# A change to a kernel

A Trainium2 kernel in raw Bass. Each change is traced through the code before it is run; then its result is given, and at the end why.

## The inputs

From the reference program:

~~~python
D_MODEL = 1024
BATCH = 1
SEQ = 256
DEPTH = 2
CHUNK = 64
N_MIXERS = 3
ALPHA = (2.0 * DEPTH) ** 0.25
BETA = (8.0 * DEPTH) ** -0.25
LN_EPS = 1e-5
RMS_EPS = 1e-6
SC_WIDTH = 3
MLA_HEADS = 8
QK_NOPE = 128
QK_ROPE = 64
V_HEAD = 128
Q_LORA = 3 * D_MODEL // 8
KV_LORA = D_MODEL // 4
ROPE_THETA = 10000.0
Q_BLOCK = 128
CONF_WIDTH = 31
D_FF = 4 * D_MODEL
N_A = len(range(0, DEPTH, N_MIXERS))
N_B = len(range(1, DEPTH, N_MIXERS))
N_C = len(range(2, DEPTH, N_MIXERS))
DEPTH_2 = 1
LEFT_CHUNKS = 8
BAND = LEFT_CHUNKS + 1
EPS = 1e-5
D_FF_2 = 2816
SSD_HEADS = 16
SSD_HEAD_DIM = 64
SSD_INNER = SSD_HEADS * SSD_HEAD_DIM
SSD_GROUPS = 2
SSD_STATE = 128
CONV_WIDTH = 4
CONV_DIM = SSD_INNER + 2 * SSD_GROUPS * SSD_STATE
ATT_HEADS = 8
ATT_HEAD_DIM = 64
ATT_INNER = ATT_HEADS * ATT_HEAD_DIM
MAX_REL = 256
MIX_WIDTH = SSD_INNER + ATT_INNER
PROJ_DIM = SSD_INNER + CONV_DIM + SSD_HEADS + 3 * ATT_INNER
_drawn_inputs = setup_inputs
def setup_inputs(seed=0):
    out = dict(first_inputs(seed))
    for name, value in second_inputs(seed + 1).items():
        if name != "x":
            out[name + "_2"] = value
    return out
def setup_inputs(seed=0):
    import zlib
    import numpy as np
    out = dict(_drawn_inputs(seed))
    spreads = {}
    factors = {'mla_g_q': 8.0,
     'mla_g_kv': 8.0,
     'ffn1_norm_2': 5.394,
     'mix_norm_2': 2.936,
     'conv_b_2': 15.315,
     'ssd_norm_2': 27.529,
     'rel_bias_2': 26.563,
     'ffn2_norm_2': 23.028,
     'final_norm_2': 22.773,
     'd_skip_2': 46.108}
    for name, (base, spread) in spreads.items():
        noise = np.random.default_rng([zlib.crc32(name.encode()), seed]).standard_normal(out[name].shape)
        drawn = base * np.exp(spread * noise) if base else spread * noise
        out[name] = __import__('jax').numpy.asarray(drawn.astype(out[name].dtype))
    for name, factor in factors.items():
        out[name] = (out[name] * factor).astype(out[name].dtype)
    return out
~~~

## The kernel

This version passes the check below. Parts that the changes do not touch are left out, as marked.

~~~python
from contextlib import ExitStack
import numpy as np
import concourse.bass as bass
from concourse import mybir
F32 = mybir.dt.float32
F32R = mybir.dt.float32r
BF16 = mybir.dt.bfloat16
ACT = mybir.ActivationFunctionType
ALU = mybir.AluOpType
AX_X = mybir.AxisListType.X
P = 128
TOKENS = 256
# ... lines 13 to 18 left out
RING = 4
# ... lines 20 to 65 left out
def two_blocks(nc, t, consts, out):
# ... lines 67 to 78 left out
    S_MLA = S_FF[0] + N_FF
# ... lines 80 to 86 left out
    DQ, KV, UQ, UK, UV, WO = S_MLA, S_MLA + 2, S_MLA + 4, S_MLA + 8, S_MLA + 9, S_MLA + 10
# ... lines 88 to 93 left out
    for m in range(UQ, UQ + 4):
# ... lines 95 to 104 left out
    with ExitStack() as ctx:
# ... lines 106 to 142 left out
        acc = ctx.enter_context(nc.psum_tensor("acc", [P, 4, HALF], F32))
# ... lines 144 to 147 left out
        after = cst[:, C_AFTER:C_AFTER + P]
# ... lines 149 to 202 left out
        act_step, dve_step, pool_step = sem("act_step"), sem("dve_step"), sem("pool_step")
# ... lines 204 to 217 left out
        mla = Sems("mla", "rows latent_ps sumsq rstd latent turned t_hi t_lo pe pe_lo qk_out swapped rotated k_ps values")
# ... lines 219 to 264 left out
        def _(sp):
# ... lines 266 to 356 left out
            for j in range(4):
                place_free(UQ + j)
                dst = raw3(UQ + j, KQ, UQ_COLS)
                for h in range(2):
                    load(UQ + j, dst[:, :, h * NOPE:(h + 1) * NOPE], w[:, :, 2 * j + h, 0:NOPE])
                    r0 = 2 * NOPE + h * ROPE
                    load(UQ + j, dst[:, :, r0:r0 + ROPE], w[:, :, 2 * j + h, NOPE:])
            for m, name in ((UK, "mla_w_uk"), (UV, "mla_w_uv")):
# ... lines 365 to 506 left out
        def _(act):
# ... lines 508 to 705 left out
                    n = s + 3 + j
                    act.wait_ge(slab_used, off + (n + 3))
                    small_out(tmp_a, 0)
                    rounded(n + 2 + RING)
                    act.wait_ge(q["summed"], 2 * c + (2 * before + 3))
                    gate()
                def c_par(j):
                    return j // 3 % 2
                with act.Fori(0, GLU_PASSES) as it:
                    for j in range(0, 12, 3):
                        rounded = lambda m: round_slab_at(m, 12 * it)
                        chunk(12 * it, 4 * it + j // 3, j, rounded)
                        next_gate(12 * it, 4 * it + j // 3, j, rounded)
                n = s + N_SG - 6
                act.wait_ge(slab_used, n + 1)
                small_out(tmp_b, 2)
                round_slab(n + RING)
                act.wait_ge(q["hidden"], before + SG_CHUNKS - 2)
                hidden_hi(hh[:, CT:2 * CT, :])
                act.wait_ge(slab_used, n + 2)
                small_out(tmp_a, 0)
                round_slab(n + 1 + RING)
                act.wait_ge(q["summed"], 2 * (before + SG_CHUNKS - 1) - 1)
                gate()
                act.wait_ge(slab_used, n + 3)
                small_out(tmp_b, 2)
                act.wait_ge(q["hidden"], before + SG_CHUNKS - 1)
                end_hidden_hi()
                round_slab(n + 2 + RING)
            operand_hi(1, [0])
            round_slab(S_FF[0] + 2)
            operand_hi(1, [1])
            mlp_part(0, 1)
            round_slab(S_MLA + 1)
            operand_hi(2, [0])
            round_slab(S_MLA + 2)
            round_slab(S_MLA + 3)
            operand_hi(2, [1])
            def latent_hi(g, k, n):
                act.wait_ge(mla["turned"], g + 1)
                copy(latent_parts[g][0][:, k:k + n, :],
                     latent_bank[g][:, 0:n * TOKENS].rearrange("p (k n) -> p k n", k=n)).then_inc(mla["t_hi"], 1)
            act.wait_ge(slab_used, DQ + 2)
            for tile in range(TILES):
                nc.scalar.activation((tmp_a, tmp_b)[tile][:, 0:Q_LORA],
                                     acc[:, 2 * tile, 0:Q_LORA], ACT.Square, scale=float(Q_LORA) ** -0.5,
                                     accum_out=sumsq[:, tile:tile + 1]).then_inc(mla["sumsq"], 1)
            round_slab(DQ + RING)
            round_slab(DQ + 1 + RING)
            for tile in range(TILES):
                if tile:
                    latent_hi(0, 0, 2)
                    latent_hi(1, 2, 1)
                act.wait_ge(mla["latent_ps"], 1 + tile)
                nc.scalar.activation((tmp_c, tmp_d)[tile][:, 0:KV_LORA], acc[:, 2 * tile + 1, 0:KV_LORA], ACT.Square,
                                     scale=float(KV_LORA) ** -0.5, accum_out=sumsq[:, 2 + tile:3 + tile])\
                    .then_inc(mla["sumsq"], 1)
            act.wait_ge(slab_used, KV + 2)
            copy(pe_raw[:, 0, :], up[3][:, 0:TOKENS]).then_inc(mla["pe"], 1)
            act.wait_ge(const_landed, 64)
            copy(swap_r[:, :], swap).then_inc(mla["pe"], 1)
            def unrotated_hi(r):
                act.wait_ge(mla["pe"], 2 * r + 2)
                if r:
                    act.wait_ge(mla["swapped"], r)
                    act.wait_ge(mla["pe_lo"], r)
                copy(pe_hi, pe_raw[:, r % 2, :]).then_inc(mla["pe"], 1)
            unrotated_hi(0)
            round_slab(KV + RING)
            round_slab(KV + 1 + RING)
            latent_hi(2, KQ, 2)
            for j in range(4):
                act.wait_ge(slab_used, UQ + j + 1)
                if j:
                    act.wait_ge(mla["rotated"], j + 1)
                copy(pe_raw[:, (j + 1) % 2, :], up[2 + j % 2][:, 0:TOKENS], scale=-QK_SCALE).then_inc(mla["pe"], 1)
                copy(q_nope[:, 2 * j:2 * j + 2, :], up[j % 2][:, :].rearrange("p (h n) -> p h n", h=2), scale=-QK_SCALE)\
                    .then_inc(mla["qk_out"], 1)
                if j < 3:
                    unrotated_hi(j + 1)
# ... lines 786 to 794 stand in the diff
                else:
                    act.wait_ge(slab_used, UK + 1)
                copy(k_nope[:, 2 * j:2 * j + 2, :], up[j][:, :].rearrange("p (h n) -> p h n", h=2))\
                    .then_inc(mla["qk_out"], 1)
            def attention(i, scale, maxima, prob, s_tile, t_bank, o_hi, o_tiles):
                q = att[i]
                def exps(h):
                    act.wait_ge(q["negmax"], maxima * (h + 1))
                    if h >= 2:
                        act.wait_ge(q["turned"], h - 1)
                    S = s_tile(h)
                    nc.scalar.activation(prob[:, h % 2, 0:P], S[:, 0:P], ACT.Exp, scale=scale,
                                         bias=head_max[:, 1, h, 0:1], accum_out=head_sum[:, 0, h, 0:1])\
                        .then_inc(q["probs"], 1)
                    nc.scalar.activation(prob[:, h % 2, P:384], S[:, P:384], ACT.Exp, scale=scale,
                                         bias=head_max[:, 1, h, 1:2], accum_out=head_sum[:, 0, h, 1:2])\
                        .then_inc(q["probs"], 1)
                def turned_out(g):
                    act.wait_ge(q["turned"], g + 1)
                    if g >= 2:
                        act.wait_ge(q["o_ps"], g - 1)
                    copy(prob_t[:, g % 2, :], t_bank[:, 0:384]).then_inc(q["t_out"], 1)
                def output(g):
                    act.wait_ge(q["o_ps"], g + 1)
                    dst, src = o_tiles(g)
# ... lines 820 to 825 stand in the diff
                    copy(rope_keys[half], k_rot[half, i, :]).then_inc(mla["t_hi"], 1)
                for half, i in rope_high:
                    copy(rope_key_rest[1 - i][half], k_rot[half, 1 - i, :]).then_inc(mla["t_hi"], 1)
            exps_a, turned_a, output_a = attention(0, -1.0, 2, prob_a, lambda h: up[h % 2], up[2],
                                                   lambda d: xh[d[0], d[1], :], mla_out)
            for h in range(HEADS + 3):
                if h >= 3:
                    output_a(h - 3)
                if h < HEADS:
                    exps_a(h)
                if h == 1:
                    rope_parts_hi()
                if 1 <= h <= HEADS:
                    turned_a(h - 1)
                if h == 1:
                    act.wait_ge(slab_used, UV + 1)
                    copy(v_a[:, 0, :].rearrange("p (h n) -> p h n", h=2), acc[:, 0:2, :]).then_inc(mla["values"], 1)
                if 2 <= h <= 5:
                    act.wait_ge(mla["values"], TILES)
                    seed(h - 2, (norm[2]["tok"], 2 * TILES), ALPHA)
                if h in (6, 7):
                    round_slab((UK, UV)[h - 6] + RING)
                if h == 9:
                    round_slab(WO + RING)
            round_slab(WO + 1 + RING)
            operand_hi(3, [0])
            round_slab(S_FF[1] + 2)
            operand_hi(3, [1])
            mlp_part(1, 3)
            prepare_sqrt()
            round_slab(S_SG[0] + 1)
            mean_squares(4, [0])
            first_part(4, 0, RMS_EPS)
            mean_squares(4, [1])
            deviation(4, 0)
            operand_hi(4, [0])
            round_slab(S_SG[0] + 2)
            mean_squares(4, [2])
            first_part(4, 1, RMS_EPS)
            mean_squares(4, [3])
            deviation(4, 1)
            operand_hi(4, [1])
            glu_part(0, 4)
            acc_squares(5, S_HY - 1, (0, 1))
            keep_residual(0)
            keep_residual(1)
            round_slab(S_HY + 1)
            operand_hi(5, [0])
            round_slab(S_HY + 2)
            for n in (2, 3):
                acc_squares(5, S_HY - 1, [n])
                keep_residual(n)
            round_slab(S_HY + 3)
            operand_hi(5, [1])
            for tile in range(TILES):
                act.wait_ge(slab_used, HV + 3)
                copy(v_b[:, tile, 0:VDT // 2], acc[:, 2 * tile, 0:VDT // 2]).then_inc(hy["v_out"], 1)
            round_slab(HV + RING)
            round_slab(HV + 1 + RING)
            act.wait_ge(hy["dt_abs"], 1)
            nc.scalar.activation(dt_work[:, 2, :], dt_work[:, 1, :], ACT.Exp).then_inc(hy["dt_exp"], 1)
            act.wait_ge(hy["rows"], 64)
            nc.scalar.activation(dt_work[:, 9, 0:SSD_HEADS], a_row, ACT.Exp).then_inc(hy["dt_exp"], 1)
            round_slab(HV + 2 + RING)
            def conv_out(j):
                act.wait_ge(hy["conv"], j + 1)
                dst = xs_t[:, CT * j:CT * j + CT, :] if j < 4 else bc_t[:, CT * (j - 4):CT * (j - 4) + CT, :]
                nc.scalar.activation(dst, (tmp_a, tmp_b)[j % 2][:, :].rearrange("p (f n) -> p f n", f=CT), ACT.Silu)\
                    .then_inc(hy["xbc"], 1)
            for j in range(6):
                act.wait_ge(slab_used, HX + j + 1)
                cy = (tmp_a, tmp_b)[j % 2]
                if j >= 2:
                    act.wait_ge(hy["xbc"], j - 1)
                for f in range(CT):
                    ft = CT * j + f
                    nc.scalar.activation(
                        cy[:, f * TOKENS:(f + 1) * TOKENS], up[j % 4][:, f * TOKENS:(f + 1) * TOKENS], ACT.Identity,
                        scale=cols[:, ROW_XBC + (XBC_TAPS - 1) * XT + ft:][:, 0:1],
                        bias=cols[:, ROW_XBC_B + ft:][:, 0:1]).then_inc(hy["tap0"], 1)
# ... lines 906 to 998 left out
        def _(dve):
# ... lines 1000 to 1007 left out
            def split_slab(m):
                if m >= N_SLABS:
                    return
                dve.wait_ge(hi_done, m + 1)
                w = width[m]
                rest(weight_lo[:, m % RING, 0:w], raw[:, m % RING, 0:w], weight_hi[:, m % RING, 0:w])\
                    .then_inc(lo_done, 1)
# ... lines 1015 to 1191 left out
                    dve.wait_ge(q["summed"], 2 * c)
                    vec.tensor_tensor(tmp_d[:, :], tmp_b[:, :], tmp_c[:, :], ALU.mult).then_inc(q["hidden"], 1)
                first_chunks(2 + i, s, CT, True, q["chunk"])
                summed(2 * before + 1, 0, tmp_a)
                split_slab(s + 6)
                def chunk(c, j, split):
                    n = s + 3 + j
                    par = (j // 3 + 1) % 2
                    summed(2 * c + (2 * before + 2), 2, tmp_b)
                    gated(c + (before + 1))
                    split(n + RING)
                    dve.wait_ge(q["hidden_hi"], c + (before + 1))
                    hidden_lo(par, tmp_d).then_inc(q["chunk"], 1)
                def next_gate(c, j, split):
                    n = s + 3 + j
                    split(n + 1 + RING)
                    summed(2 * c + (2 * before + 3), 0, tmp_a)
                    split(n + 2 + RING)
                with dve.Fori(0, GLU_PASSES) as it:
                    for j in range(0, 12, 3):
                        split = lambda m: split_slab_at(m, 12 * it)
                        chunk(4 * it + j // 3, j, split)
                        next_gate(4 * it + j // 3, j, split)
                n, c = s + N_SG - 6, before + SG_CHUNKS - 2
                chunk(SG_CHUNKS - 3, 12 * GLU_PASSES, split_slab)
                summed(2 * c + 1, 0, tmp_a)
                split_slab(n + 1 + RING)
                summed(2 * c + 2, 2, tmp_b)
                gated(c + 1)
                dve.wait_ge(q["hidden_hi"], c + 1)
                end_rest(tmp_d).then_inc(q["chunk"], 1)
                split_slab(n + 2 + RING)
            mlp_part(0)
            def slab_and_low_rows(m, b):
                split_slab(m)
                operand_lo(b, [0])
            layer_norm(2, S_MLA - 1, 32, "tok", lambda: slab_and_low_rows(S_MLA + 1, 2))
            operand_lo(2, [1])
            split_slab(S_MLA + 2)
            split_slab(S_MLA + 3)
            dve.wait_ge(mla["rows"], 32)
            dve.wait_ge(mla["rstd"], 1)
            for tile in range(TILES):
                vec.scalar_tensor_tensor(latent_q[:, tile, :], acc[:, 2 * tile, 0:Q_LORA], rstd[:, tile:tile + 1], g_q,
                                         ALU.mult, ALU.mult).then_inc(mla["latent"], 1)
            split_slab(DQ + RING)
            split_slab(DQ + 1 + RING)
            def rotate(r, parts):
                dve.wait_ge(mla["swapped"], r + 1)
                if r >= 1:
                    dve.wait_ge(mla["rotated"], r + 1)
                vec.tensor_tensor(tmp_c[:, 0:TOKENS], pe_raw[:, r % 2, :], cos, ALU.mult)
                then(vec.tensor_tensor(tmp_d[:, 0:TOKENS], acc[:, 3, 0:TOKENS], sin, ALU.mult))
                for dst, half in parts:
                    vec.tensor_tensor(dst, tmp_c[half, 0:TOKENS], tmp_d[half, 0:TOKENS], ALU.add).then_inc(mla["rotated"], 1)
            def latent_rest(g, k, n):
                high, low = latent_parts[g]
                dve.wait_ge(mla["t_hi"], g + 1)
                rest(low[:, k:k + n, :], latent_bank[g][:, 0:n * TOKENS].rearrange("p (k n) -> p k n", k=n),
                     high[:, k:k + n, :]).then_inc(mla["t_lo"], 1)
            latent_rest(0, 0, 2)
            latent_rest(1, 2, 1)
            for tile in range(TILES):
                dve.wait_ge(mla["rstd"], 2 + tile)
                vec.scalar_tensor_tensor(latent_kv[:, tile, :], acc[:, 2 * tile + 1, 0:KV_LORA],
                                         rstd[:, 2 + tile:3 + tile], g_kv, ALU.mult, ALU.mult)\
                    .then_inc(mla["latent"], 1)
            def unrotated_lo(r):
                dve.wait_ge(mla["pe"], pe_high(r))
                if r:
                    dve.wait_ge(mla["swapped"], r)
                rest(pe_lo, pe_raw[:, r % 2, :], pe_hi).then_inc(mla["pe_lo"], 1)
            unrotated_lo(0)
            split_slab(KV + RING)
            split_slab(KV + 1 + RING)
            latent_rest(2, KQ, 2)
            rotate(0, [(k_rot[c, i, :], c) for i, c in enumerate((slice(0, ROPE), slice(ROPE, P)))])
            unrotated_lo(1)
            for j in range(4):
                if j < 2:
# ... lines 1272 to 1281 stand in the diff
                        .then_inc(att[0]["negmax"], 1)
            def biased(h, S):
                if h >= 2:
                    dve.wait_ge(att[1]["turned"], h - 1)
                else:
                    dve.wait_ge(hy["bias_ready"], 1)
                for n, (a, b) in enumerate(((0, P), (P, 384))):
                    ins = vec.tensor_tensor_reduce(prob_b[:, h % 2, a:b], S[:, a:b], hankel[:, h, 0:b - a][:, ::-1], 1.0, MASKED,
                                                   ALU.add, ALU.max, head_max[:, 0, h, n:n + 1])
                then(ins)
                vec.tensor_scalar(head_max[:, 1, h, :], head_max[:, 0, h, :], -1.0, None, ALU.mult)\
                    .then_inc(att[1]["negmax"], 1)
            def attention(i, prob, s_bank, row_max, o_part, o_lo, o_hi):
                q = att[i]
                def scaled(g):
                    dve.wait_ge(q["probs"], 2 * g + 2)
                    then(vec.reciprocal(head_sum[:, 1, g, :], head_sum[:, 0, g, :]))
                    for a, b, n in ((0, P, 0), (P, 384, 1)):
                        vec.tensor_scalar(prob[:, g % 2, a:b], prob[:, g % 2, a:b], head_sum[:, 1, g, n:n + 1], None,
                                          ALU.mult).then_inc(q["normed"], 1)
                def maxima(h):
                    dve.wait_ge(q["scores"], h + 1)
                    row_max(h, s_bank[h % 2])
                def output(g):
                    dve.wait_ge(q["o_hi"], g + 1)
                    dst, src = o_part(g)
                    rest(o_lo(dst), src, o_hi(dst)).then_inc(q["o_lo"], 1)
                return scaled, maxima, output
            def rope_parts_lo():
                for (half, i), (other, _) in zip(rope_high, rope_high[::-1]):
                    dve.wait_ge(mla["t_hi"], 4 + i)
                    rest(hh[other, :, i * P:(i + 1) * P], q_rot[half, :, late_queries], hh[half, :, i * P:(i + 1) * P])\
                        .then_inc(mla["t_lo"], 1)
                for half, i in rope_high:
                    dve.wait_ge(mla["t_hi"], 6 + i)
                    rest(rope_key_rest[i][half], k_rot[half, i, :], rope_keys[half]).then_inc(mla["t_lo"], 1)
            scaled_a, maxima_a, output_a = attention(0, prob_a, up[0:2], smallest, mla_out, lambda d: xl[d[0], d[1], :],
                                                     lambda d: xh[d[0], d[1], :])
            for h in range(HEADS + 3):
                if h == 1 or 3 <= h <= HEADS:
                    scaled_a(h - 1)
                if h < HEADS:
                    maxima_a(h)
                if h == 1:
                    scaled_a(1)
                if h >= 3:
                    output_a(h - 3)
                if h == 1:
# ... lines 1330 to 1337 stand in the diff
            operand_lo(3, [1])
            mlp_part(1)
            def second_slab_and_rows():
                split_slab(S_SG[0] + 1)
                rms_root(4, 0)
                rms_norm(4, gain2[:, :], (2, 4), 48, [0])
            layer_norm(4, S_SG[0] - 1, 48, "resid", second_slab_and_rows, roots=(1, 3))
            operand_lo(4, [0])
            rms_root(4, 1)
            rms_norm(4, gain2[:, :], (2, 4), 48, [1])
            operand_lo(4, [1])
            glu_part(0)
            rms_norm(5, gain[:, :], (1, 2), 16, [0], of_acc=True)
            split_slab(HV + 1)
            operand_lo(5, [0])
            split_slab(HV + 2)
            rms_norm(5, gain[:, :], (1, 2), 16, [1], of_acc=True)
            split_slab(HV + 3)
            operand_lo(5, [1])
            dve.wait_ge(slab_used, HV + 3)
            for tile in range(TILES):
                vec.tensor_copy(v_b[:, tile, VDT // 2:], acc[:, 2 * tile + 1, 0:ATT_INNER - VDT // 2])\
                    .then_inc(hy["v_out"], 1)
            split_slab(HV + RING)
            split_slab(HV + 1 + RING)
            x_dt, neg_abs, e_dt, z_dt, z2_dt, series, dt, _, adt, exp_a = [dt_work[:, i, :] for i in range(10)]
            minus_adt = z_dt
            dve.wait_ge(hy["rows"], 64)
            for tile in range(TILES):
                sl = slice(tile * SSD_HEADS, (tile + 1) * SSD_HEADS)
                ins = vec.tensor_tensor(x_dt[:, sl], acc[:, 2 * tile + 1, VDT // 2 - SSD_HEADS:VDT // 2], dtb_row, ALU.add)
            then(ins)
            then(vec.tensor_scalar(neg_abs, x_dt, -1.0, None, ALU.mult))
            vec.tensor_tensor(neg_abs, neg_abs, x_dt, ALU.min).then_inc(hy["dt_abs"], 1)
            split_slab(HV + 2 + RING)
            dve.wait_ge(hy["dt_exp"], 2)
            then(vec.tensor_scalar(z_dt, e_dt, 2.0, None, ALU.add))
            then(vec.reciprocal(z_dt, z_dt))
            then(vec.tensor_tensor(z_dt, z_dt, e_dt, ALU.mult))
            then(vec.tensor_tensor(z2_dt, z_dt, z_dt, ALU.mult))
            then(vec.tensor_scalar(series, z2_dt, 1.0 / 19, None, ALU.mult))
            for k in (17, 15, 13, 11, 9, 7, 5, 3):
                then(vec.scalar_tensor_tensor(series, series, 1.0 / k, z2_dt, ALU.add, ALU.mult))
            then(vec.scalar_tensor_tensor(series, series, 1.0, z_dt, ALU.add, ALU.mult))
            then(vec.tensor_scalar(dt, x_dt, 0.0, None, ALU.max))
            then(vec.scalar_tensor_tensor(dt, series, 2.0, dt, ALU.mult, ALU.add))
            for tile in range(TILES):
                sl = slice(tile * SSD_HEADS, (tile + 1) * SSD_HEADS)
                ins = vec.tensor_tensor(minus_adt[:, sl], dt[:, sl], exp_a[:, 0:SSD_HEADS], ALU.mult)
            then(ins)
            vec.tensor_scalar(adt, minus_adt, -1.0, None, ALU.mult).then_inc(hy["adt"], 1)
            for j in range(6):
                cy, ps = (tmp_a, tmp_b)[j % 2], up[j % 4]
                dve.wait_ge(hy["tap0"], CT * (j + 1))
                for back in (1, 2, 3):
                    for f in range(CT):
                        o = f * TOKENS
                        row = ROW_XBC + (XBC_TAPS - 1 - back) * XT + CT * j + f
                        ins = vec.scalar_tensor_tensor(
                            cy[:, o + back:o + TOKENS], ps[:, o:o + TOKENS - back], cols[:, row:row + 1],
                            cy[:, o + back:o + TOKENS], ALU.mult, ALU.add)
                    if back < 3:
                        then(ins)
                ins.then_inc(hy["conv"], 1)
                split_slab(HX + j + RING)
                if j == 4:
                    dve.wait_ge(hy["cum_ps"], 1)
                    for tile, c in enumerate((64, 48)):
                        vec.tensor_copy(dt_work[:, 4, tile * SSD_HEADS:(tile + 1) * SSD_HEADS], acc[:, 2, c:c + SSD_HEADS])\
                            .then_inc(hy["cum_out"], 1)
                    vec.tensor_copy(rows[0:TILES * SSD_HEADS, :], acc[0:TILES * SSD_HEADS, 2, P:2 * P])\
                        .then_inc(hy["cum_rows"], 1)
            dve.wait_ge(hy["cum_out"], TILES)
            split_slab(HQK + RING)
            def dt_rows(tile):
                for h in range(2):
                    g = 2 * tile + h
                    dve.wait_ge(hy["xs_out"], g + 1)
                    hd = tile * SSD_HEADS + 8 * h
                    vec.tensor_tensor(heads(xdt[:, tile, h * HALF:(h + 1) * HALF]), heads(acc[:, g, :]),
# ... lines 1418 to 1524 left out
        def _(pe):
# ... lines 1526 to 1725 left out
                weights(m)
                pe.wait_ge(q["chunk"], before + FF_CHUNKS - 3)
                down_product(m, *hidden(0), CT)
                weights(m + 1)
                wide_product(m + 1, 2)
                last_products(b, CT, [(m + 2 + n, *rows, lambda c=before + FF_CHUNKS - 2 + n: pe.wait_ge(q["chunk"], c))
                                      for n, rows in enumerate((hidden(1), hidden(0), end_hidden()))], at, turn)
            def glu_part(i, b, src, at=None, turn=None):
                s, q, before, sums = S_SG[i], glu, i * (SG_CHUNKS + 1), 2 * i * (SG_CHUNKS - 1)
                first_chunks(2 + i, b - 1, src, s, CT, (q["chunk"], before + 2))
                def up_and_down(off, c, m, par):
                    weights(m, off)
                    pe.wait_ge(q["chunk"], c + (before + 2))
                    wide_product(m, 2)
                    weights(m + 1, off)
                    down_product(m + 1, *hidden(par), CT)
                def next_gate(off, c, m):
                    weights(m + 2, off)
                    pe.wait_ge(q["summed"], 2 * c + (sums + 1))
                    wide_product(m + 2, 0)
                with pe.Fori(0, GLU_PASSES) as it:
                    for j in range(4):
                        up_and_down(12 * it, 4 * it + j, s + 3 + 3 * j, j % 2)
                        next_gate(12 * it, 4 * it + j, s + 3 + 3 * j)
                m, c = s + N_SG - 6, SG_CHUNKS - 3
                weights(m)
                pe.wait_ge(q["chunk"], c + (before + 2))
                wide_product(m, 2)
                weights(m + 1)
                pe.wait_ge(q["summed"], 2 * c + (sums + 1))
                wide_product(m + 1, 0)
                weights(m + 2)
                pe.wait_ge(q["summed"], 2 * c + (sums + 2))
                wide_product(m + 2, 2)
                last_products(b, CT, [(m + 3 + n, *rows, lambda c=before + SG_CHUNKS - 1 + n: pe.wait_ge(q["chunk"], c))
                                      for n, rows in enumerate((hidden(0), hidden(1), end_hidden()))], at, turn)
            mlp_part(0, 2, x_tok, (2, 0, 0), lambda: turn_tile(2, x_tok, 0))
            def token_product(m, dst, n, step, k_tiles, x_tile, first, last, tiles=range(TILES)):
                for tile in tiles:
                    for k in range(k_tiles):
                        c = k * step
                        cut = slice(tile * P, (tile + 1) * P)
                        ins = token_block([dst(tile)], xh[:, x_tile + k, cut], xl[:, x_tile + k, cut],
                                          [weight_hi[:, m % RING, c:c + n]], [weight_lo[:, m % RING, c:c + n]],
                                          first and k == 0, last and k == k_tiles - 1)
                return ins
            def key_latent(j, tile):
                return token_product(KV + j, lambda t: acc[:, 2 * t + 1, 0:KV_LORA], KV_LORA, KV_COLS, 4, 4 * j,
                                     j == 0, j == 1, [tile])
            fresh_product(2, DQ, BY_FOUR, [acc[:, 0, 0:Q_LORA]], Q_LORA, 0, lambda: turn_tile(2, x_tok, 1), 4)
            fresh_product(2, DQ, BY_FOUR, [acc[:, 2, 0:Q_LORA]], Q_LORA, 1)
            def turn_latent(g):
                pe.wait_ge(mla["latent"], TILES if g < 2 else 2 * TILES)
                blocks = (((0, 0), (0, 1), (1, 0), (1, 1)), ((2, 0), (2, 1)), ((0, 0), (0, 1), (1, 0), (1, 1)))[g]
                src = latent_kv if g == 2 else latent_q
                for n, (k, tile) in enumerate(blocks):
                    ins = nc.tensor.transpose(latent_bank[g][:, n * P:(n + 1) * P], src[:, tile, k * P:(k + 1) * P], ident)
                ins.then_inc(mla["turned"], 1)
            for tile in range(TILES):
                for j in range(2):
                    weights(KV + j)
                    if tile and j:
                        turn_latent(0)
                        turn_latent(1)
                    ins = key_latent(j, tile)
                ins.then_inc(mla["latent_ps"], 1)
            for j in range(2):
                up_block(up[3][:, 0:TOKENS], KV + j, KV_LORA, KV_COLS, 4, 4 * j, 0, j == 0, j == 1)\
                    .then_inc(slab_used, 1)
            def partner(r):
                pe.wait_ge(mla["pe"], pe_high(r))
                if r:
                    pe.wait_ge(mla["rotated"], r + 1)
                mm(acc[:, 3, 0:TOKENS], swap_r[:, :], pe_hi, start=True, stop=False)
                pe.wait_ge(mla["pe_lo"], r + 1)
                mm(acc[:, 3, 0:TOKENS], swap_r[:, :], pe_lo, start=False, stop=True).then_inc(mla["swapped"], 1)
            pe.wait_ge(mla["t_lo"], 2)
            for j in range(4):
                weights(UQ + j)
                if j >= 2:
# ... lines 1806 to 1816 stand in the diff
                if j < 2:
# ... lines 1818 to 1826 stand in the diff
                    if h >= 2:
                        pe.wait_ge(q[scores_read], per_head_read * (h - 1))
                    S = s_bank[h % 2]
                    score(h, 0, S[:, 0:P])
                    ins = score(h, 1, S[:, P:384])
                    (masks(S) if masks else ins).then_inc(q["scores"], 1)
                def turn_probs(g):
                    pe.wait_ge(q["normed"], 2 * g + 2)
                    if g:
                        pe.wait_ge(q["t_out"], g)
                    for n in range(3):
                        ins = nc.tensor.transpose(t_bank[:, n * P:(n + 1) * P], prob[:, g % 2, n * P:(n + 1) * P], ident)
                    ins.then_inc(q["turned"], 1)
                def outputs(g):
                    pe.wait_ge(q["t_out"], g + 1)
                    if o_banks <= g < own_banks:
                        pe.wait_ge(q["o_lo"], g - o_banks + 1)
                    o = o_dst(g)
                    mm(o, v(0, g), prob_t[:, g % 2, 0:TOKENS], start=True, stop=False, skip_group_check=True)
                    mm(o[:, P:TOKENS], v(1, g), prob_t[:, g % 2, TOKENS:384], start=False, stop=True,
                       skip_group_check=True).then_inc(q["o_ps"], 1)
                def step(g, between=None):
                    if g < HEADS:
                        turn_probs(g)
                    if g + 2 < HEADS:
                        scores(g + 2)
                    if between:
                        between()
                    if g:
                        outputs(g - 1)
                return scores, step
            def mla_score(h, tile, dst):
                queries, keys = slice(tile * P, (tile + 1) * P), slice(0, (tile + 1) * P)
                mm(dst, q_nope[:, h, queries], k_nope[:, h, keys], start=tile == 0, stop=False, skip_group_check=True)
                if tile and h >= 2:
                    if h == 2:
                        pe.wait_ge(mla["t_hi"], 9)
                        pe.wait_ge(mla["t_lo"], 7)
                    mm(dst, rope_queries(h), rope_keys, start=False, stop=False, skip_group_check=True)
                    mm(dst, rope_queries(h), rope_key_rest[h % 2], start=False, stop=False, skip_group_check=True)
                else:
                    mm(dst, q_rot[:, h // 2, queries], k_rot[:, h % 2, keys], start=False, stop=False, skip_group_check=True)
            def mla_masks(S):
                ends = S.rearrange("p (t n) -> p t n", t=TILES)[:, :, P - ATTN_CHUNK:P]
                return mm(ends, mask_row[:, :], mask_ones[:, :, :], start=False, stop=True, skip_group_check=True)
            def latent_rows(c):
                return (lambda j, cut: xh[:, CT * c + j, cut]), (lambda j, cut: xl[:, CT * c + j, cut])
# ... lines 1874 to 1885 stand in the diff
                    cut = slice(tile * P, (tile + 1) * P)
                    c = [slice(k * D + h * HALF, k * D + (h + 1) * HALF) for h in range(2)]
                    ins = token_block([acc[:, 2 * tile + h, :] for h in range(2)],
                                      xh[:, KQ + k, cut], xl[:, KQ + k, cut],
                                      [weight_hi[:, UV % RING, x] for x in c], [weight_lo[:, UV % RING, x] for x in c],
                                      k == 0, k == KKV - 1)
            ins.then_inc(slab_used, 1)
            def values_ready():
                pe.wait_ge(mla["values"], TILES)
            def first_rows():
                weights(WO)
                heads_out(0)
                pe.wait_ge(seeded, 12)
                down_product(WO, *latent_rows(0), CT)
            def second_rows_of_first_tile():
                weights(WO + 1)
                heads_out(1)
                for j in range(CT):
                    down_block(WO + 1, *latent_rows(1), j, 0, (0, 1), False, False)
            pe.wait_ge(mla["qk_out"], 8)
            for g in range(HEADS + 1):
                if g == 1:
                    step(g, values_ready)
                elif g == 6:
                    step(g, first_rows)
                elif g == 8:
                    step(g, second_rows_of_first_tile)
                else:
                    step(g)
            last_products(3, CT, [(WO + c, *latent_rows(c), lambda c=c: heads_out(c)) for c in (1, 2, 3)],
                          (2, 0, 0), lambda: turn_tile(3, x_tok, 0), 1)
            mlp_part(1, 4, x_tok, None, None)
            turn_tile(4, normed, 0)
            glu_part(0, 5, normed, (1, 0, 1), lambda: turn_tile(5, normed, 0))
            pe.wait_ge(norm[5]["resid"], TILES)
            fresh_product(5, HV, VDT_K, [acc[:, n, 0:VDT // 2] for n in (0, 1)], VDT // 2, 0, lambda: turn_tile(5, normed, 1))
            pe.wait_ge(norm[5]["resid"], 2 * TILES)
            fresh_product(5, HV, VDT_K, [acc[:, n, 0:VDT // 2] for n in (2, 3)], VDT // 2, 1)
            for j in range(6):
                weights(HX + j)
                if j >= 4:
                    pe.wait_ge(hy["conv"], j - 3)
                up_product(HX + j, up[j % 4])
                if j == 3:
                    pe.wait_ge(hy["adt"], 1)
                    pe.wait_ge(hy["v_out"], 2 * TILES)
                    mm(acc[0:TILES * SSD_HEADS, 2, P:2 * P], dt_work[:, 8, :], tri, start=True, stop=True)
                    mm(acc[:, 2, 32:32 + SSD_HEADS], after, adt_tile(0), start=True, stop=True)
                    mm(acc[:, 2, 32 + SSD_HEADS:64], tri, adt_tile(1), start=True, stop=True)
                    mm(acc[:, 2, 64:64 + SSD_HEADS], tri, adt_tile(0), start=True, stop=True).then_inc(hy["cum_ps"], 1)
            def keys_queries(j):
                weights(HQK + j)
                if j < 2:
                    pe.wait_ge(hy["conv"], 3 + j)
                else:
                    pe.wait_ge(hy["qk_out"], j - 1)
                up_product(HQK + j, up[2 + j % 2])
            keys_queries(0)
            def turn_rows(tile):
                for h in range(2):
                    for j in range(4):
                        ins = nc.tensor.transpose(acc[:, 2 * tile + h, j * P:(j + 1) * P],
                                                  xs_t[:, 4 * h + j, tile * P:(tile + 1) * P], ident)
                    ins.then_inc(hy["xs_ps"], 1)
            pe.wait_ge(hy["xbc"], 4)
            turn_rows(0)
            keys_queries(1)
            pe.wait_ge(hy["decays"], 1)
            turn_rows(1)
            pe.wait_ge(hy["xbc"], 6)
            for g in range(SSD_GROUPS):
                mm(up[g][:, 0:TOKENS], bc_t[:, g, 0:P], bc_t[:, 2 + g, :], start=True, stop=True)
                mm(up[g][:, TOKENS:384], bc_t[:, g, P:TOKENS], bc_t[:, 2 + g, P:TOKENS], start=True, stop=True)\
                    .then_inc(hy["cb_ps"], 1)
            keys_queries(2)
            pe.wait_ge(hy["xs_out"], 2)
            pe.wait_ge(hy["cb"], 1)
            pe.wait_ge(hy["cb_act"], 2)
            for g in range(SSD_GROUPS):
                mm(acc[:, g, :], cb_off[:, g, :], xdt_end[:, g * HALF:(g + 1) * HALF], start=True, stop=True)\
# ... lines 1966 to 2070 left out
~~~

## The check

Each version is built for the chip and then run in the instruction-level simulator with its race detector on. The run must end, and the outputs must be finite and agree with the reference within bounds. A version can fail by a data race, a semaphore race, a deadlock, NaN or inf, wrong values, a read of memory that it has not written, or a refusal by the build. The simulator fills memory that was never written with NaN and refuses most reads of bytes that still belong to an earlier tile. The race detector takes semaphore waits and drains, with what follows from them, as order. Queue order serves between TensorE's matmuls and transposes, except in the row-tile case below; on another engine it does not order a compute instruction's write after an earlier compute instruction's read, whatever the distance. It also counts as data races, when nothing orders them, two engines on one PSUM bank and 32-partition quadrant, reads included; two matmuls from different row tiles of one tiling mode into one bank and quadrant; and two Pool instructions in which different Q7 cores both read or both write the same 16 partitions, the cores being counted from each operand's start partition. A wait on an engine's compute instruction covers its earlier compute instructions. Most reads of SBUF or PSUM bytes last written under another tensor's name are refused, padding included.

## Change 1, to the kernel above

~~~diff
--- before.py
+++ after.py
@@ -786,9 +786,9 @@
                 if j < 2:
                     round_slab(UQ + j + RING)
             round_slab(UQ + 2 + RING)
-            unrotated_hi(4)
             for j in range(4):
                 if j == 2:
+                    unrotated_hi(4)
                     round_slab(UQ + 3 + RING)
                 if j < 3:
                     act.wait_ge(mla["k_ps"], j + 1)
@@ -820,6 +820,7 @@
                     copy(o_hi(dst), src).then_inc(q["o_hi"], 1)
                 return exps, turned_out, output
             def rope_parts_hi():
+                act.wait_ge(mla["rotated"], 6)
                 for half, i in rope_high:
                     copy(hh[half, :, i * P:(i + 1) * P], q_rot[half, :, late_queries]).then_inc(mla["t_hi"], 1)
                 for half, i in rope_high:
@@ -1272,10 +1273,10 @@
                     split_slab(UQ + j + RING)
                 if j == 3:
                     split_slab(UQ + 2 + RING)
+                    unrotated_lo(4)
                 rotate(j + 1, [(q_rot[:, j, :], slice(0, P))])
-                if j < 3:
+                if j < 2:
                     unrotated_lo(j + 2)
-            split_slab(UQ + 3 + RING)
             def smallest(h, S):
                 for n, (a, b) in enumerate(((0, P), (P, 384))):
                     vec.tensor_reduce(head_max[:, 1, h, n:n + 1], S[:, a:b], axis=AX_X, op=ALU.min)\
@@ -1330,8 +1331,8 @@
                     rope_parts_lo()
                     dve.wait_ge(slab_used, UV + 1)
                     vec.tensor_copy(halves(v_a[:, 1, :]), acc[:, 2:4, :]).then_inc(mla["values"], 1)
-                if h in (7, 8):
-                    split_slab((UK, UV)[h - 7] + RING)
+                if h in (5, 7, 8):
+                    split_slab((UQ + 3, 0, UK, UV)[h - 5] + RING)
                 if h == 9:
                     split_slab(WO + RING)
             layer_norm(3, WO + 3, 32, "tok", lambda: slab_and_low_rows(WO + 1 + RING, 3))
@@ -1806,11 +1807,11 @@
                     pe.wait_ge(mla["qk_out"], j - 1)
                 for f in range(2):
                     up_block(up[j % 2][:, f * TOKENS:(f + 1) * TOKENS], UQ + j, f * NOPE, UQ_COLS, KQ, parts=(hh, hl))
+                    if f == 0 and j:
+                        partner(j - 1)
                 up_block(up[2 + j % 2][:, 0:TOKENS], UQ + j, 2 * NOPE, UQ_COLS, KQ, parts=(hh, hl)).then_inc(slab_used, 1)
                 if j == 0:
                     turn_latent(2)
-                if j < 3:
-                    partner(j)
             weights(UK)
             pe.wait_ge(mla["t_lo"], 3)
             for j in range(4):
@@ -1818,9 +1819,9 @@
                     pe.wait_ge(mla["qk_out"], 3 + j)
                 for f in range(2):
                     ins = up_block(up[j][:, f * TOKENS:(f + 1) * TOKENS], UK, (2 * j + f) * NOPE, D, KKV, KQ)
+                    if f == 0 and j in (0, 3):
+                        partner(3 + j // 3)
                 ins.then_inc(mla["k_ps"] if j < 3 else slab_used, 1)
-                if j < 2:
-                    partner(3 + j)
             def attention(i, score, scores_read, per_head_read, prob, v, s_bank, t_bank, o_dst, o_banks, own_banks=HEADS, masks=None):
                 q = att[i]
                 def scores(h):
@@ -1874,12 +1875,13 @@
             def heads_out(c):
                 pe.wait_ge(att[0]["o_lo"], CT * c + 2)
             pe.wait_ge(pool_ready, 4)
-            pe.wait_ge(mla["rotated"], 6)
+            pe.wait_ge(mla["rotated"], 3)
             pe.wait_ge(mla["qk_out"], 6)
             scores, step = attention(0, mla_score, "probs", 2, prob_a, lambda kt, h: v_a[:, kt, h * P:(h + 1) * P], up[0:2], up[2],
                                      lambda h: mla_out(h)[1], 1, HEADS - 2, mla_masks)
             scores(0)
             scores(1)
+            pe.wait_ge(mla["rotated"], 6)
             weights(UV)
             for k in range(KKV):
                 for tile in range(TILES):
~~~

### Trace

1. The hunks in order.
- ACT: `unrotated_hi(4)` moves from before the key loop to its `j == 2` trip. Touches `pe_hi` and `mla["pe"]`.
- ACT: `rope_parts_hi` gains a wait for `rotated` 6.
- DVE: `unrotated_lo(4)` moves from after `rotate(3)` to after the split of UQ+6. The split of UQ+7 leaves this place.
- DVE: the split of UQ+7 reappears at h = 5 of the attention loop, through a four-entry tuple.
- PE: `partner(0..2)` move between the two halves of UQ trips 1..3, writing `acc[:, 3]`.
- PE: `partner(3)` and `partner(4)` move inside UK trips 0 and 3.
- PE: the wait for `rotated` 6 becomes 3 before `scores(0)`; 6 is awaited before the UV product.

2. Counts. ACT raises `pe` to 1 (first `pe_raw`), 2 (`swap_r`) and 3 (hi(0)). After that, raw(r) makes 2r+2 and hi(r) makes 2r+3, so hi(4) still makes 11. `rotate(0)` adds two and each later rotate adds one, so `rotated` is r+2 after rotate(r). The definition of `pe_high` is left out. The order of `pe` increments is unchanged, so each count still names the same copy.

3. Does UQ trip 1 start too early without `partner(0)` before it? Its first half writes `up[1][:, 0:256]`. The departed waits were `pe` for hi(0) and `pe_lo` 1. `pe.wait_ge(mla["t_lo"], 2)` before the loop covers the readers of latent banks 0 and 1. `up[3]` was read by the first `pe_raw` copy. It is written only by the rope block, after both halves, and `partner(0)` with its `pe` wait stands before that block. `latent_bank[2]` has its definition left out, but its readers `latent_hi(2)` and `latent_rest(2)` follow hi(0) and lo(0) on their queues, so the moved waits never covered them. No order is lost.

4. `partner(0)` writes `acc[:, 3]`, last read as the tile 1 key latent. `turn_latent(2)` on PE waits `latent` 4. That DVE read had itself waited for `rstd`, and the ACT square precedes `rstd` by data. The bank is free. A start=True in bank acc 3 between two halves of `up[1]` clears only acc 3's bits, since the Trainium skill's PSUM page confines that clear to the bank written. Nor are the halves one open group: each is its own product.

5. Could the later partners form a cycle?
- ACT trip 0: hi(1) waits `swapped` 1 and `pe_lo` 1. PE reaches `partner(0)` after `weights(UQ + 1)`, a slab rounded and split as DQ+5, before these waits. It closes.
- ACT trip 1: `slab_used` UQ+2 and `rotated` 2. rotate(0) needs only `swapped` 1. hi(2) waits `swapped` 2; PE trip 2 needs `qk_out` 1, which precedes hi(1) on ACT, then `pe` 5, `rotated` 2 and `pe_lo` 2. lo(1) precedes rotate(1) on DVE.
- DVE j=0: split UK needs ACT's rounding after hi(1). Then rotate(1) and lo(2), with `pe` 7.
- PE trip 3: `qk_out` 2, first half, `partner(2)` with `pe` 7, `rotated` 3, `pe_lo` 3. All come from earlier work.
- DVE j=1: split UV, rotate(2), lo(3) with `pe` 9. ACT hi(3) needs `swapped` 3. It closes.

6. End of the chain. UK trip 0 waits `qk_out` 3, writes its first half, then `partner(3)` waits `pe` 9, `rotated` 4 and `pe_lo` 4. The last is lo(3), before rotate(3). DVE j=2 runs rotate(3) on `swapped` 4 and, with `if j < 2`, no lo. DVE j=3 splits UQ+6, rounded by ACT just after its UQ loop, then lo(4) waits for hi(4).

7. hi(4) now stands after ACT copies of key trips 0 and 1. Those need `k_ps` 1 and 2; PE gives them with `qk_out` 3 and 4, both from ACT's UQ trips 2 and 3. PE trip 2 has no wait. In trip 3, `partner(4)` waits `pe` 11, `rotated` 5 and `pe_lo` 5. None of these needs `k_ps` 3 or the final `slab_used`. ACT round of UQ+7 follows hi(4) and needs the slot of UQ+3, already used. No cycle.

8. Buffers on that stretch. `pe_hi` overwritten by hi(4): readers are `partner(3)` and lo(3), covered by `swapped` 4 and `pe_lo` 4. `pe_lo` overwritten by lo(4): `swapped` 4. `pe_raw[:, 0]` for r=4: ACT trip 3 waits `rotated` 4, after rotate(2). `acc[:, 3]` overwritten by `partner(4)`: `rotated` 5, after rotate(3) read it. ACT key copies once followed hi(4)'s waits. `k_ps` 1 now follows `partner(3)`, which had `pe_lo` 4 and is itself `swapped` 4, so these two events remain before them.

9. UK writes `up[0]` after `qk_out` 3 and `up[1]` after 4. `up[2]` and `up[3]` were read by the raw copies of trips 2 and 3, which precede `qk_out` 3 and 4 on ACT.

10. Are the first scores too early with `rotated` 3? Heads 0 and 1 read `q_rot[:, 0]`, from rotate(1), which makes 3, and `k_rot`, from rotate(0). `k_nope[:, 0:2]` is `qk_out` 5, while S in `up[0]` and `up[1]` needs the copies of `qk_out` 5 and 6; 6 is awaited. Head 2 starts in step(0), after the wait for 6.

11. The UV product writes all four acc banks. rotate(4) reads `acc[:, 3]`, and its increment is the sixth. The new wait for 6 is before `weights(UV)`, so neither WAR nor bank conflict remains.

12. Did the old wait for 6 serve others through `scores`? DVE `smallest` writes only `head_max`, which rotate does not read. ACT's exps wait `negmax`, raised after rotate(4) on DVE, and a wait covers that engine's earlier instructions. `rope_parts_lo` on DVE reads `q_rot` and `k_rot` written by DVE itself. The Trainium skill's VectorE page says queue order is not enough there. Its `t_hi` waits follow ACT's new `rotated` 6, so the order holds.

13. Deferred split. h=5 gives index 0, UQ+3+RING; h=7 gives UK, h=8 gives UV; the 0 at index 1 is never selected. `lo_done` stays in slab order: WO+1, WO+2, WO+3. ACT rounded WO+1 before attention. PE needs its low part at g = 8, `weights(WO + 1)`. DVE at h=5 needs only head 4's probabilities, head 5's scores and output 2, all before that. Reloading raw for WO+5 waits for a later round, after h=9.

14. Forecast. No printed line leaves a fault. The riskiest access is the UV product's write of `acc[:, 3]` against rotate(4), closed by the `rotated` 6 wait before `weights(UV)`. Next is rope's same-engine read, closed by the new ACT wait. Values are unchanged, as only order moves. The version should pass; left-out helper bodies keep a small doubt.

Verdict before the run: it passes the check (chance of passing: 91 in 100).

### Result

The version passed the check. It also gave the right result on a Trainium2 chip.

## Why change 1 passed

A near version failed with a data race:

~~~text
PsumBankConflict: PSUM bank conflict (core 0): PE WRITE(acc) and the earlier DVE READ(acc) both use PSUM bank 3, partitions 0-31, and nothing orders them: the earlier instruction is DVE instruction #210 and engine PE is only synchronized with DVE instructions through #208.
Prior Instruction I-2350 : DVE TensorTensor out=[dt.float32@tmp_d_set:[[512, 128], [1, 256]]] in=[dt.float32@acc_set+1536:[[2048, 128], [1, 256]], dt.float32@cst_set+768:[[1024, 128], [1, 256]]] op=AluOpType.mult  update:S[dve_step]++1
[cut]
~~~

From that version to this one:

~~~diff
--- before.py
+++ after.py
@@ -1882,4 +1882,5 @@
             scores(0)
             scores(1)
+            pe.wait_ge(mla["rotated"], 6)
             weights(UV)
             for k in range(KKV):
~~~

The easiest place to break is the start of the UV product. Its `token_block` writes `acc[:, 2 * tile + h, :]`, so it covers acc banks 0 to 3. Bank 3 also holds the rotary partner, which `rotate(4)` reads through `acc[:, 3, 0:TOKENS]` times `sin`.

The change lowers the wait before `scores(0)` from `rotated` 6 to 3. That still covers the first two heads, since `rotate(0)` brings the count to 2 and `rotate(1)` to 3. It says nothing of `rotate(4)`, whose add makes 6. The line `pe.wait_ge(mla["rotated"], 6)` before `weights(UV)` restores that order.

The near version differs by this line alone. Its message names a PE write of `acc` and a DVE TensorTensor multiply that reads `acc_set+1536` into `tmp_d_set`. An offset of 1536 fp32 elements is bank 3 at 512 per bank. DVE #210 is likely the sin multiply of `rotate(4)`: the DVE wait that reaches furthest on PE there is `pe_lo` 5 in `partner(4)`, since the later `rotated` 3 is an earlier DVE instruction. That fits #208 as `unrotated_lo(4)`, followed by the cos and sin multiplies.

The deciding rule, one PSUM bank and quadrant on two engines with nothing ordering them, is in the message and in the Trainium skill's page "PSUM — Partial Sum Buffer".

The trace in hindsight. Step 11 decided it: it names the UV product's four banks, the read of `acc[:, 3]` by `rotate(4)` and the wait for 6. Step 10 rightly shows why 3 is enough for heads 0 and 1. One sentence of step 13 has the order backwards: the ACT round after h = 9 is `round_slab(WO + 1 + RING)`, which reads raw for WO+5, so that round needs the reload, and the reload cannot wait for it. What must hold is that the reload waits for the moved split of WO+1. 

The passing run settles for the simulator the doubts over cycles in steps 5 to 7 and over the moved split in step 13. Step 2 rested on the left-out `pe_high`, and step 13 on left-out load waits for the raw slot. The chip run gave the right result as well, which shows that one run only.

To carry over. When a PE wait on another engine's progress is lowered so that early matmuls can start, list every later PSUM write that the old count protected, and check that the full count is awaited before the first write into a bank that engine still reads.
